# A change to a kernel

A Trainium2 kernel in raw Bass. Each change is traced through the code before it is run; then its result is given, and at the end why.

## The inputs

From the reference program:

~~~python
D_MODEL = 1024
BATCH = 1
SEQ = 256
DEPTH = 1
CHUNK = 64
Q_BLOCK = 128
RET_HEADS = 4
RET_HEAD_DIM = 128
RET_WIDTH = RET_HEADS * RET_HEAD_DIM
FOX_HEADS = 8
FOX_HEAD_DIM = 64
FOX_WIDTH = FOX_HEADS * FOX_HEAD_DIM
MIX_WIDTH = RET_WIDTH + FOX_WIDTH
IN_PROJ_WIDTH = 4 * RET_WIDTH + 3 * FOX_WIDTH + FOX_HEADS
ROPE_BASE = 10000.0
N_EXPERTS = 32
TOP_K = 4
D_FF = D_MODEL
SWIGLU_ALPHA = 1.702
SWIGLU_LIMIT = 7.0
EXPERT_BLOCK = 256
RMS_EPS = 1e-5
GN_EPS = 1e-5
kernel_name = "hybrid_retention_fox_moe_block"
_drawn_inputs = setup_inputs
def setup_inputs(seed: int = 0) -> dict:
    key = jax.random.key(seed)
    ks = jax.random.split(key, 14)
    f32 = jnp.float32
    x = jax.random.normal(ks[0], (BATCH, SEQ, D_MODEL), f32)
    norm_mix_g = 1.0 + 0.02 * jax.random.normal(ks[1], (DEPTH, D_MODEL), f32)
    w_in = jax.random.normal(ks[2], (DEPTH, D_MODEL, IN_PROJ_WIDTH), f32) * D_MODEL ** -0.5
    b_forget = jax.random.uniform(ks[3], (DEPTH, FOX_HEADS), f32, minval=1.0, maxval=6.0)
    w_out = jax.random.normal(ks[4], (DEPTH, MIX_WIDTH, D_MODEL), f32) * MIX_WIDTH ** -0.5
    norm_ffn_g = 1.0 + 0.02 * jax.random.normal(ks[5], (DEPTH, D_MODEL), f32)
    w_router = jax.random.normal(ks[6], (DEPTH, D_MODEL, N_EXPERTS), f32) * D_MODEL ** -0.5
    b_router = 0.01 * jax.random.normal(ks[7], (DEPTH, N_EXPERTS), f32)
    w_exp_in = jax.random.normal(ks[8], (DEPTH, N_EXPERTS, D_MODEL, 2 * D_FF), f32) * D_MODEL ** -0.5
    b_exp_in = 0.01 * jax.random.normal(ks[9], (DEPTH, N_EXPERTS, 2 * D_FF), f32)
    w_exp_out = jax.random.normal(ks[10], (DEPTH, N_EXPERTS, D_FF, D_MODEL), f32) * D_FF ** -0.5
    b_exp_out = 0.01 * jax.random.normal(ks[11], (DEPTH, N_EXPERTS, D_MODEL), f32)
    norm_final_g = 1.0 + 0.02 * jax.random.normal(ks[12], (D_MODEL,), f32)
    return {"x": x, "norm_mix_g": norm_mix_g, "w_in": w_in, "b_forget": b_forget,
            "w_out": w_out, "norm_ffn_g": norm_ffn_g, "w_router": w_router,
            "b_router": b_router, "w_exp_in": w_exp_in, "b_exp_in": b_exp_in,
            "w_exp_out": w_exp_out, "b_exp_out": b_exp_out, "norm_final_g": norm_final_g}
def setup_inputs(seed=0):
    import zlib
    import numpy as np
    out = dict(_drawn_inputs(seed))
    spreads = {}
    factors = {'b_exp_in': 8.0, 'b_exp_out': 8.0, 'norm_final_g': 2.886}
    for name, (base, spread) in spreads.items():
        noise = np.random.default_rng([zlib.crc32(name.encode()), seed]).standard_normal(out[name].shape)
        drawn = base * np.exp(spread * noise) if base else spread * noise
        out[name] = __import__('jax').numpy.asarray(drawn.astype(out[name].dtype))
    for name, factor in factors.items():
        out[name] = (out[name] * factor).astype(out[name].dtype)
    return out
~~~

## The kernel

This version passes the check below. Parts that the changes do not touch are left out, as marked.

~~~python
from contextlib import ExitStack
import numpy as np
import concourse.bass as bass
from concourse import mybir
F32 = mybir.dt.float32
BF16 = mybir.dt.bfloat16
I32 = mybir.dt.int32
U32 = mybir.dt.uint32
ALU = mybir.AluOpType
ACT = mybir.ActivationFunctionType
AX = mybir.AxisListType
P = 128
SEQ, DM = 256, 1024
TT = SEQ // P
KC = DM // P
NW = 512
RET_HEADS, RET_D = 4, 128
FOX_HEADS, FOX_D = 8, 64
CHUNK = 64
EXPERTS, TOP_K = 32, 4
SLOTS = 64
ROUNDS = SEQ // SLOTS
UNPICKED = 1024.0
RMS_EPS = GN_EPS = 1e-5
LIMIT, ALPHA = 7.0, 1.702
# ... lines 26 to 32 stand in the diff
    CONST_AT[_name] = (_n, _w)
    _n += _w
CONST_W = _n
def constant_table():
    t = np.zeros((P, CONST_W), np.float32)
    def put(name, a):
        at, w = CONST_AT[name]
        t[:a.shape[0], at:at + w] = a.reshape(a.shape[0], w)
# ... lines 41 to 54 left out
    for key0, query0, at, n in ((0, 0, 0, SEQ), (P, P, SEQ, P)):
# ... lines 56 to 61 left out
    ids = np.arange(SLOTS)
    none = np.full(SLOTS, 0.5)
    put("slot_ids", np.broadcast_to(np.concatenate([ids, none, none, ids]), (P, 4 * SLOTS)).astype(np.float32))
    put("expert_ids", np.broadcast_to(np.arange(EXPERTS), (P, EXPERTS)).astype(np.float32))
# ... lines 66 to 71 stand in the diff
    + [("fq0", "act"), ("fq1", "act"), ("fz", "dve"), ("fk0", "act"), ("fk1", "act")]
    + [("fqT0", "dve"), ("fqT1", "dve")]
    + [("rq0", "dve"), ("rq1", "dve"), ("fkT0", "act"), ("fkT1", "act")]
# ... lines 75 to 77 left out
    + [("rqT0", "dve"), ("rqT1", "dve"), ("rkT0", "act"), ("rkT1", "act")]
    + [("rv0", "act"), ("rv1", "act")]
    + [(f"pT{g}", "dve" if g % 2 else "act") for g in range(6)]
# ... lines 81 to 92 stand in the diff
          ("fv", 3072, 0), ("rv", 1024, 1), ("rg", 1536, 2)]
FZ_COL = 3584
SLOT_OF = {name: s for name, _, s in CHUNKS}
OUT_ORDER = [4, 5, 6, 7, 0, 1, 2, 3]
ARENA = {
# ... lines 98 to 101 left out
    "rqT": (12288, 1024), "rkT": (13312, 1024),
    "rv": (14336, 1024), "rg": (15360, 1024), "augq": (14336, 1024), "augk": (15360, 1024),
    "eg": (16384, 1024), "on": (17408, 1024),
# ... lines 105 to 111 stand in the diff
}
ARENA_W = 19968
ROOT_COLS = [slice(0, 2), slice(2, 6), slice(6, 10), slice(10, 11), slice(11, 12), slice(12, 14)]
RING_W2 = KC * 2 * DM
RING_W = RING_W2 + KC * DM
def build(nc, x, norm_mix_g, w_in, b_forget, w_out, norm_ffn_g, w_router, b_router,
          w_exp_in, b_exp_in, w_exp_out, b_exp_out, norm_final_g, table, out):
    with ExitStack() as ctx:
        def sb(name, shape, dt=F32):
            return ctx.enter_context(nc.sbuf_tensor(name, shape, dt))
        def sem(name):
            return ctx.enter_context(nc.semaphore(name))
        ring = sb("ring", [P, RING_W])
        arena = sb("arena", [P, ARENA_W])
        const = sb("const", [P, CONST_W])
# ... lines 127 to 134 stand in the diff
        causal_h = sb("causal_h", [P, P], BF16)
        b_fox = sb("b_fox", [FOX_HEADS, 1])
        w_rt = sb("w_rt", [P, KC, EXPERTS])
        b_rt = sb("b_rt", [P, EXPERTS])
        ss = sb("ss", [P, 2 * TT])
        negmax = sb("negmax", [P, TT * FOX_HEADS])
        psum_p = sb("psum_p", [P, TT * FOX_HEADS])
        rsum_p = sb("rsum_p", [P, TT * FOX_HEADS])
        stats = sb("stats", [P, RET_HEADS, 6])
        mv = sb("mv", [P, RET_HEADS, 2])
        root_of = sb("root_of", [P, 14])
# ... lines 146 to 151 stand in the diff
        gate4 = sb("gate4", [P, TT, TOP_K])
        gsum = sb("gsum", [P, TT])
        negtop = sb("negtop", [P, TT])
        picked = sb("picked", [P, TT, EXPERTS], BF16)
# ... lines 156 to 158 left out
        most = sb("most", [1, 1], I32)
        sel = sb("sel", [P, TT, SLOTS], BF16)
        sel_row = sb("sel_row", [3 * EXPERTS, SLOTS], BF16)
        psum = ctx.enter_context(nc.psum_tensor("psum", [P, BANKS, NW], F32))
        def area(name, *shape):
            at, w = ARENA[name]
            v = arena[:, at:at + w]
            if len(shape) == 2:
                v = v.rearrange("p (a b) -> p a b", a=shape[0])
            if len(shape) == 3:
                v = v.rearrange("p (a b c) -> p a b c", a=shape[0], b=shape[1])
            return v
        def c(name):
            at, w = CONST_AT[name]
            return const[:, at:at + w]
# ... lines 174 to 180 stand in the diff
        rq, rk, rv, rg, eg, on = (area(n, TT, NW) for n in ("rq", "rk", "rv", "rg", "eg", "on"))
        fqT, fkTe, fkTo = (area(n, 4, SEQ) for n in ("fqT", "fkTe", "fkTo"))
        rqT, rkT = (area(n, RET_HEADS, SEQ) for n in ("rqT", "rkT"))
        rot = area("rot", 2, NW)
        rsc = area("rsc", RET_HEADS, 384)
        augq, augk = (area(n).bitcast(BF16).rearrange("p (h t) -> p h t", h=FOX_HEADS) for n in ("augq", "augk"))
        zwork = area("zwork", 7, SEQ)
        z_parts = area("z_parts").bitcast(BF16)[0:FOX_HEADS, :].rearrange("p (s t) -> p s t", s=6)
        onehot, gated = (area(n).rearrange("p (t j e) -> p t j e", t=TT, j=TOP_K) for n in ("onehot", "gated"))
# ... lines 190 to 196 stand in the diff
        bias, bias_rest = area("bias"), area("bias_rest")
        bias_rows, bias_part = area("bias_rows").bitcast(BF16), area("bias_part").bitcast(BF16)
        xT = area("xT", KC, SLOTS)
        gm, lc, lg, sg, act, y = (area(n) for n in ("gm", "lc", "lg", "sg", "act", "y"))
        actT, cab = area("actT", 4, P), area("cab", 4, P)
        gs = area("gs", TT, 4 * SLOTS)
        result = area("result", TT, DM)
# ... lines 204 to 208 left out
        x_in, const_in, tables_in, gain_in, small_in = ([sem(f"x_in{t}") for t in range(TT)], sem("const_in"),
                                                        sem("tables_in"), sem("gain_in"), sem("small_in"))
        halves_ready = sem("halves_ready")
        chunk_in = {name: sem(f"{name}_in") for name, _, _ in CHUNKS}
        wout_in = [sem(f"wout_in{j}") for j in range(2)]
        bias_in, gains_in, aug_in = sem("bias_in"), sem("gains_in"), sem("aug_in")
        psum_full = sem("psum_full")
        freed = {"act": sem("freed_by_act"), "dve": sem("freed_by_dve")}
        dve_done, act_done = sem("dve_done"), sem("act_done")
        xn_ready, aug_zero, gate_f, neg_f = sem("xn_ready"), sem("aug_zero"), sem("gate_f"), sem("neg_f")
        z_abs, z_ln = sem("z_abs"), sem("z_ln")
# ... lines 220 to 225 stand in the diff
        w1_in = [sem(f"w1_in{k}") for k in range(KC)]
        w2_in = [sem(f"w2_in{k}") for k in range(KC)]
        w1_used, w2_used = sem("w1_used"), sem("w2_used")
        sel_ready, gath_done, xT_ready = sem("sel_ready"), sem("gath_done"), sem("xT_ready")
        row_ready, rows_used = sem("row_ready"), sem("rows_used")
        h_ready, gm_ready, lc_ready, lg_ready, sg_ready, a_ready = (
            sem("h_ready"), sem("gm_ready"), sem("lc_ready"), sem("lg_ready"), sem("sg_ready"), sem("a_ready"))
# ... lines 233 to 239 stand in the diff
        x_dram = x[0].rearrange("(t p) d -> p t d", p=P)
        out_dram = out[0].rearrange("(t p) d -> p t d", p=P)
# ... lines 242 to 259 stand in the diff
        block = ctx.enter_context(nc.Block())
        def rounds(eng, body):
            need = eng.alloc_register(f"need_{eng.engine.name}")
            eng.reg_mov(need, SLOTS)
            with eng.Fori(0, ROUNDS) as r:
                with eng.If(eng.snap(need) > r * SLOTS):
                    body(r)
                    eng.wait_ge(routed, 1)
                    eng.reg_load(need, most[0:1, 0:1])
        @block.sync
        def _(sp):
# ... lines 271 to 273 left out
            for t in range(TT):
                sp.dma_start(acc[:, t, :], x_dram[:, t, :]).then_inc(x_in[t], 16)
# ... lines 276 to 280 left out
            for name, gone in (("fv", "fq1"), ("rv", "fk1"), ("rg", "rq1")):
                sp.wait_ge(psum_full, full(gone))
                load_chunk(name)
            def one_round(r):
                with sp.Fori(0, EXPERTS) as e:
# ... lines 286 to 289 left out
                    for k in range(KC):
                        if k < KC - 1:
                            sp.wait_ge(w2_used, (KC - 1) * i + k + 1)
                        else:
                            sp.wait_ge(psum_full, full("out3"))
                            sp.wait_ge(y_done, i + 1)
                        sp.dma_start(w2[:, k, :], w_exp_out[0, e, k * P:(k + 1) * P, :]).then_inc(w2_in[k], 16)
                for t in range(TT):
                    sp.wait_ge(final_ready, TT * r + t + 1)
                    sp.dma_start(out_dram[:, t, :], result[:, t, :]).then_inc(stored, 16)
# ... lines 300 to 303 left out
        def _(pool):
# ... lines 305 to 316 left out
            pool.wait_ge(psum_full, full("qk5"))
            for s in range(3):
                rows = bias[s * EXPERTS:(s + 1) * EXPERTS, :]
                pool.dma_start(rows[:, 0:2 * DM], b_exp_in[0]).then_inc(bias_in, 16)
                pool.dma_start(rows[:, 2 * DM:3 * DM], b_exp_out[0]).then_inc(bias_in, 16)
            n = 3 * EXPERTS
            pool.wait_ge(bias_in, 16 * 6)
            pool.wait_ge(psum_full, full("rs3"))
            nc.gpsimd.tensor_copy(bias_part[0:n, :], bias[0:n, :]).then_inc(pool_done, 1)
            pool.wait_ge(pool_done, 1)
            nc.gpsimd.tensor_tensor(bias_rest[0:n, :], bias[0:n, :], bias_part[0:n, :], ALU.subtract).then_inc(pool_done, 1)
            pool.wait_ge(psum_full, full("rg1"))
            pool.dma_start(area("g_ffn"), norm_ffn_g[0:1, :].to_broadcast([P, DM])).then_inc(gains_in, 16)
            pool.dma_start(area("g_final"), norm_final_g.rearrange("(a d) -> a d", a=1).to_broadcast([P, DM])) \
                .then_inc(gains_in, 16)
            pool.wait_ge(psum_full, full("pv1"))
# ... lines 333 to 343 stand in the diff
        def _(pe):
            mm = nc.tensor.matmul
            for first in (cT_done, rows_used, y_done):
                pe.sem_inc(first, 1)
            def transposes(name, pieces):
                for j, piece in enumerate(pieces):
                    ins = nc.tensor.transpose(bank(name)[:, j * P:(j + 1) * P], piece, ident)
                ins.then_inc(psum_full, 1)
            def project(name):
                pe.wait_ge(chunk_in[name], 16)
                for t in range(TT):
                    free_bank(pe, f"{name}{t}")
                    for k in range(KC):
                        ins = mm(bank(f"{name}{t}"), uT[:, k, t * P:(t + 1) * P], chunk_ap(name)[:, k, :],
# ... lines 358 to 365 stand in the diff
            pe.wait_ge(freed["act"], drained("uT2"))
            pe.wait_ge(freed["dve"], drained("uT3"))
# ... lines 368 to 371 left out
            ins.then_inc(psum_full, 1)
            project("fk")
            pe.wait_ge(freed["act"], drained("fq1"))
# ... lines 375 to 378 left out
            pe.wait_ge(freed["act"], drained("fk1"))
# ... lines 380 to 383 left out
            pe.wait_ge(freed["dve"], drained("fqT1"))
            pe.wait_ge(freed["act"], drained("fkT1"))
# ... lines 386 to 388 left out
            for g, (t, h0, nh, keys) in enumerate(QK_GROUPS):
# ... lines 390 to 398 left out
                ins.then_inc(psum_full, 1)
# ... lines 400 to 406 left out
            pe.wait_ge(psum_full, full("fv1"))
# ... lines 408 to 414 left out
            pe.wait_ge(freed["dve"], drained("rqT1"))
            pe.wait_ge(freed["act"], drained("rkT1"))
            for h in range(RET_HEADS):
                free_bank(pe, f"rs{h}")
                mm(bank(f"rs{h}")[:, 0:SEQ], rkT[:, h, 0:P], rqT[:, h, :], start=True, stop=True)
                mm(bank(f"rs{h}")[:, SEQ:384], rkT[:, h, P:SEQ], rqT[:, h, P:SEQ], start=True, stop=True) \
                    .then_inc(psum_full, 1)
            pe.wait_ge(psum_full, full("rv1"))
            pe.sem_inc(w1_used, 2)
            project("rg")
            pe.wait_ge(freed["act"], drained("pT4"))
            pe.wait_ge(freed["dve"], drained("pT5"))
            for g in range(2):
# ... lines 428 to 437 left out
                ins.then_inc(psum_full, 1)
            pe.wait_ge(psum_full, full("rg1"))
            pe.sem_inc(w1_used, 4)
            pe.wait_ge(freed["dve"], drained("rs3"))
            pe.wait_ge(freed["act"], drained("rv1"))
            for t in range(TT):
# ... lines 444 to 452 left out
                ins.then_inc(psum_full, 1)
            def out_chunk(j, t):
                for n in range(2):
                    ins = mm(bank(f"out{2 * t + n}"), mixT[:, OUT_ORDER[j], t * P:(t + 1) * P],
                             w2[:, j, n * NW:(n + 1) * NW], start=(j == 0), stop=(j == KC - 1))
                    if j == KC - 1:
                        ins.then_inc(psum_full, 1)
# ... lines 460 to 462 left out
            pe.wait_ge(freed["act"], drained("pv1"))
# ... lines 464 to 467 left out
            for t in range(TT):
                pe.wait_ge(ron_ready, t + 1)
                free_bank(pe, f"rT{t}")
                transposes(f"rT{t}", [on[:, t, h * P:(h + 1) * P] for h in range(RET_HEADS)])
            pe.wait_ge(freed["act"], drained("rT1"))
# ... lines 473 to 495 stand in the diff
            pos = bank("pos")
            mm(pos[:, 0:32], before_h[:, :], picked[:, 0, :], start=True, stop=True)
            mm(pos[:, 32:64], ones_h[:, :], picked[:, 0, :], start=True, stop=False)
            mm(pos[:, 32:64], before_h[:, :], picked[:, 1, :], start=False, stop=True)
            mm(pos[:, 64:96], ones_h[:, :], picked[:, 0, :], start=True, stop=False)
            mm(pos[:, 64:96], ones_h[:, :], picked[:, 1, :], start=False, stop=True).then_inc(psum_full, 1)
# ... lines 502 to 510 left out
            def combine(t):
                for half in range(2):
                    ins = mm(psum[:, CB + half, :], cab[:, 2 * half + t, :], y, start=True, stop=True)
                ins.then_inc(comb_done, 1)
            def one_round(r):
                g0 = r * (EXPERTS + 1)
# ... lines 517 to 523 stand in the diff
                    pe.wait_ge(xT_ready, g + 1)
                    pe.wait_ge(lc_ready, i + 1)
                    for k in range(KC):
# ... lines 527 to 573 left out
                pe.wait_ge(y_ready, (r + 1) * EXPERTS + 1)
                pe.wait_ge(cab_ready, (r + 1) * EXPERTS + r + 1)
                pe.wait_ge(comb_added, 2 * (g0 + EXPERTS) + 1)
# ... lines 577 to 587 stand in the diff
                eng.dma_start(b_fox[:, :], b_forget[0].rearrange("(p a) -> p a", a=1)).then_inc(small_in, 16)
            eng.dma_start(w_rt[:, :, :], w_router[0].rearrange("(k p) e -> p k e", p=P)).then_inc(small_in, 16)
            eng.dma_start(b_rt[:, :], b_router[0:1, :].to_broadcast([P, EXPERTS])).then_inc(small_in, 16)
            eng.dma_start(const[:, 4 * P:], table[:, 4 * P:]).then_inc(tables_in, 16)
            act_i = nc.scalar.activation
            def copy(o, i, scale=1.0):
                return act_i(o, i, ACT.Copy, scale=scale)
            eng.wait_ge(x_in[0], 16)
            act_i(xn[:, 0, :], acc[:, 0, :], ACT.Square, accum_out=ss[:, 0:1]).then_inc(sq_done, 1)
            def square_roots(event):
                cols = ROOT_COLS[event]
                eng.wait_ge(root_ready, event + 1)
                act_i(root_sqrt[:, cols], root_of[:, cols], ACT.Sqrt).then_inc(seed_ready, 1)
            square_roots(0)
            def scaled_uT(name, g):
# ... lines 603 to 609 stand in the diff
                copy(o, i, scale).then_inc(freed["act"], 1)
# ... lines 611 to 617 stand in the diff
            for t in range(TT):
                read(f"fq{t}", fq[:, t, :], bank(f"fq{t}"), scale=FOX_D ** -0.5)
            z_neg, z_exp, z_log = zwork[0:FOX_HEADS, 1, :], zwork[0:FOX_HEADS, 2, :], zwork[0:FOX_HEADS, 3, :]
            eng.wait_ge(z_abs, 1)
            act_i(z_exp, z_neg, ACT.Exp).then_inc(act_done, 1)
            eng.wait_ge(act_done, 1)
            act_i(z_log, z_exp, ACT.Ln, bias=1.0).then_inc(z_ln, 1)
            for t in range(TT):
                read(f"fk{t}", fk[:, t, :], bank(f"fk{t}"))
            for t in range(TT):
                eng.wait_ge(psum_full, full(f"fkT{t}"))
                cols = slice(t * P, (t + 1) * P)
                copy(fkTe[0:FOX_D, :, cols], four(f"fkT{t}")[0:FOX_D, :, :])
                copy(fkTo[FOX_D:P, :, cols], four(f"fkT{t}")[FOX_D:P, :, :]).then_inc(freed["act"], 1)
            for g, (t, h0, nh, keys) in enumerate(QK_GROUPS):
# ... lines 633 to 638 left out
                ins.then_inc(freed["act"], 1)
# ... lines 640 to 651 left out
            for t in range(TT):
                eng.wait_ge(psum_full, full(f"rg{t}"))
                act_i(eg[:, t, :], bank(f"rg{t}"), ACT.Exp, scale=-1.0)
                copy(rg[:, t, :], bank(f"rg{t}")).then_inc(freed["act"], 1)
            for g in range(2):
                read(f"pv{g}", mixT[:, 4 + 2 * g:6 + 2 * g, :], bank(f"pv{g}").rearrange("p (j t) -> p j t", j=2))
            for t in range(TT):
# ... lines 659 to 672 stand in the diff
                      accum_out=gsum[:, t:t + 1]).then_inc(gexp_ready, 1)
            def read_xT():
                copy(xT[:, :, :], psum[:, XT, :].rearrange("p (k s) -> p k s", k=KC)).then_inc(xT_ready, 1)
            def one_round(r):
# ... lines 677 to 679 left out
                with eng.Fori(0, EXPERTS) as e:
# ... lines 681 to 683 left out
                    act_i(sg, gm, ACT.Sigmoid, scale=ALPHA).then_inc(sg_ready, 1)
# ... lines 685 to 687 left out
                    copy(actT[:, :, :], psum[:, AT, :].rearrange("p (j q) -> p j q", j=4)).then_inc(actT_ready, 1)
                    eng.wait_ge(cT_done, i + 2)
                    eng.wait_ge(comb_done, 2 * g + 2)
                    copy(cab[:, :, :], psum[:, CT, :].rearrange("p (j q) -> p j q", j=4)).then_inc(cab_ready, 1)
                    eng.wait_ge(y_done, i + 2)
                    copy(y, psum[:, Y, :]).then_inc(y_ready, 1)
                eng.wait_ge(comb_added, 2 * (g0 + EXPERTS) + 2)
                act_i(result[:, 0, :], acc[:, 0, :], ACT.Square, accum_out=ss[:, 0:1]).then_inc(final_sq, 1)
                eng.wait_ge(final_w, r + 1)
                act_i(root_sqrt[:, ROOT_COLS[5]], root_of[:, ROOT_COLS[5]], ACT.Sqrt).then_inc(final_seed, 1)
            rounds(eng, one_round)
        @block.vector
        def _(dve):
# ... lines 701 to 704 left out
            def then(ins):
                steps[0] += 1
                ins.then_inc(dve_done, 1)
                dve.wait_ge(dve_done, steps[0])
            def inverse_roots(event, square, scale, eps):
# ... lines 710 to 713 left out
                v.tensor_scalar(w, square, scale, eps, ALU.mult, ALU.add).then_inc(root_ready, 1)
# ... lines 715 to 725 left out
            dve.wait_ge(sq_done, 1)
            inverse_roots(0, ss[:, 0:TT], 1.0 / DM, RMS_EPS)
            for t in range(TT):
                v.tensor_scalar(xn[:, t, :], acc[:, t, :], inv_root[:, t:t + 1], None, ALU.mult).then_inc(xn_ready, 1)
            dve.wait_ge(freed["act"], drained("gT"))
            for name, g in (("uT1", 1), ("uT3", 3)):
# ... lines 732 to 742 stand in the diff
            v.scalar_tensor_tensor(out=zneg, in0=zb, scalar=-1.0, in1=zb, op0=ALU.mult, op1=ALU.min).then_inc(z_abs, 1)
            dve.wait_ge(z_ln, 1)
            then(v.scalar_tensor_tensor(out=zls, in0=zb, scalar=0.0, in1=zlog, op0=ALU.min, op1=ALU.subtract))
# ... lines 746 to 751 left out
            v.tensor_tensor(z_parts[:, 2, :], znf, z_parts[:, 1, :], ALU.subtract).then_inc(gate_f, 1)
            dve.wait_ge(gate_f, 1)
            v.tensor_scalar(z_parts[:, 3:6, :], z_parts[:, 0:3, :], -1.0, None, ALU.mult).then_inc(neg_f, 1)
            def four(name):
                return bank(name).rearrange("p (j t) -> p j t", j=4)
            def read(name, o, i):
                dve.wait_ge(psum_full, full(name))
                v.tensor_copy(o, i).then_inc(freed["dve"], 1)
            for t in range(TT):
                read(f"fqT{t}", fqT[:, :, t * P:(t + 1) * P], four(f"fqT{t}"))
            def rotate(name, dst, t):
                dve.wait_ge(psum_full, full(name))
                src = bank(name).rearrange("p (h a j) -> p h a j", h=RET_HEADS, a=2)
                part = rot[:, 0, :].rearrange("p (h a j) -> p h a j", h=RET_HEADS, a=2)
# ... lines 766 to 770 left out
                v.tensor_tensor(turn[:, :, 1, :], src[:, :, 0, :], sin[:, t:t + 1, :].to_broadcast(shape), ALU.mult) \
                    .then_inc(freed["dve"], 1)
                dve.wait_ge(freed["dve"], drained(name))
                then(v.tensor_tensor(dst[:, t, :], rot[:, 0, :], rot[:, 1, :], ALU.add))
            dve.wait_ge(tables_in, 16)
# ... lines 776 to 779 left out
            for g, (t, h0, nh, keys) in enumerate(QK_GROUPS):
                dve.wait_ge(psum_full, full(f"qk{g}"))
                col = t * FOX_HEADS + h0
                v.tensor_reduce(negmax[:, col:col + nh], bank(f"qk{g}").rearrange("p (h s) -> p h s", h=nh),
                                AX.X, ALU.max, negate=True).then_inc(max_ready, 1)
            for g, (t, h0, nh, keys) in enumerate(QK_GROUPS):
                dve.wait_ge(freed["act"], drained(f"qk{g}"))
# ... lines 787 to 790 left out
                scale = rsum_p[:, col:col + nh].rearrange("p (h a) -> p h a", a=1).to_broadcast([P, nh, keys])
                v.tensor_tensor(tile, tile, scale, ALU.mult).then_inc(p_norm, 1)
# ... lines 793 to 798 left out
            for h in range(RET_HEADS):
                dve.wait_ge(psum_full, full(f"rs{h}"))
                v.tensor_tensor(rsc[:, h, :], bank(f"rs{h}")[:, 0:384], decay[:, h, :], ALU.mult) \
                    .then_inc(freed["dve"], 1)
            dve.wait_ge(freed["act"], drained("rg1"))
# ... lines 804 to 806 left out
            for t in range(TT):
                dve.wait_ge(psum_full, full(f"ro{t}"))
# ... lines 809 to 816 left out
                for h in range(RET_HEADS):
                    ins = v.tensor_scalar(on[:, t, h * P:(h + 1) * P], tile[:, h, :], mv[:, h, 0:1],
                                          inv_root[:, ROOT_COLS[1 + t].start + h:ROOT_COLS[1 + t].start + h + 1], ALU.subtract, ALU.mult)
# ... lines 820 to 826 stand in the diff
                    dve.wait_ge(psum_full, full(f"out{g}"))
                    cols = slice(n * NW, (n + 1) * NW)
# ... lines 829 to 849 stand in the diff
                shape = [P, TOP_K, EXPERTS]
                then(v.tensor_tensor(onehot[:, t, :, :], expert_ids.rearrange("p (a e) -> p a e", a=1).to_broadcast(shape),
                                     top_i[:, t, 0:TOP_K].rearrange("p (j a) -> p j a", a=1).to_broadcast(shape),
                                     ALU.is_equal))
                v.tensor_reduce(picked[:, t, :], onehot[:, t, :, :].rearrange("p j e -> p e j"), AX.X, ALU.max) \
                    .then_inc(picked_ready, 1)
# ... lines 856 to 880 stand in the diff
                for t in range(TT):
                    then(v.tensor_scalar(gate4[:, t, :], gate4[:, t, :], gsum[:, t:t + 1], None, ALU.mult))
                    then(v.tensor_tensor(gated[:, t, :, :], onehot[:, t, :, :],
                                         gate4[:, t, :].rearrange("p (j a) -> p j a", a=1).to_broadcast(shape), ALU.mult))
                    then(v.tensor_reduce(gates[:, t, :], gated[:, t, :, :].rearrange("p j e -> p e j"), AX.X, ALU.add))
# ... lines 886 to 889 left out
            def add_combined(t):
                v.tensor_tensor(acc[:, t, :], acc[:, t, :], psum[:, CB:CB + 2, :].rearrange("p b n -> p (b n)"),
                                ALU.add).then_inc(comb_added, 1)
            def one_round(r):
                g0 = r * (EXPERTS + 1)
                with dve.If(r > 0):
                    v.tensor_scalar(slot_of[:, :, :], slot_of[:, :, :], float(SLOTS), None, ALU.subtract).then_inc(moved, 1)
# ... lines 897 to 899 left out
                with dve.Fori(0, EXPERTS) as e:
# ... lines 901 to 910 left out
                    v.tensor_scalar(sel_row[:, :], ones[0:3 * EXPERTS, 0:SLOTS], piece_row[0:3 * EXPERTS, bass.ds(e, 1)],
                                    None, ALU.mult).then_inc(row_ready, 1)
                    dve.wait_ge(h_ready, i + 1)
                    v.tensor_scalar(gm, psum[:, H0, :], LIMIT, None, ALU.min).then_inc(gm_ready, 1)
                    v.tensor_scalar(lc, psum[:, H1, :], LIMIT, -LIMIT, ALU.min, ALU.max).then_inc(lc_ready, 1)
# ... lines 916 to 920 left out
                    v.tensor_tensor(act, lg, sg, ALU.mult).then_inc(a_ready, 1)
# ... lines 922 to 930 left out
                v.tensor_tensor_reduce(result[:, 1, :], acc[:, 1, :], acc[:, 1, :], 1.0, 0.0,
                                       ALU.mult, ALU.add, ss[:, 1:2]).then_inc(final_step, 1)
                dve.wait_ge(final_step, 6 * r + 1)
                dve.wait_ge(final_sq, r + 1)
                v.tensor_scalar(w, ss[:, 0:TT], 1.0 / DM, RMS_EPS, ALU.mult, ALU.add).then_inc(final_w, 1)
# ... lines 936 to 938 left out
                v.tensor_tensor(t_, root, root, ALU.mult).then_inc(final_step, 1)
                dve.wait_ge(final_step, 6 * r + 3)
                v.tensor_tensor(t_, t_, w, ALU.mult).then_inc(final_step, 1)
                dve.wait_ge(final_step, 6 * r + 4)
                v.tensor_scalar(t_, t_, -0.5, 1.5, ALU.mult, ALU.add).then_inc(final_step, 1)
                dve.wait_ge(final_step, 6 * r + 5)
                v.tensor_tensor(root, root, t_, ALU.mult).then_inc(final_step, 1)
                dve.wait_ge(final_step, 6 * r + 6)
                for t in range(TT):
                    col = cols.start + t
# ... lines 949 to 955 stand in the diff
        "w_exp_in", "b_exp_in", "w_exp_out", "b_exp_out", "norm_final_g"]
def kernel(**inputs):
# ... lines 958 to 971 left out
~~~

## The check

Each version is built for the chip and then run in the instruction-level simulator with its race detector on. The run must end, and the outputs must be finite and agree with the reference within bounds. A version can fail by a data race, a semaphore race, a deadlock, NaN or inf, wrong values, a read of memory that it has not written, or a refusal by the build. The simulator fills memory that was never written with NaN and refuses most reads of bytes that still belong to an earlier tile. The race detector takes semaphore waits and drains, with what follows from them, as order. Queue order serves between TensorE's matmuls and transposes, except in the row-tile case below; on another engine it does not order a compute instruction's write after an earlier compute instruction's read, whatever the distance. It also counts as data races, when nothing orders them, two engines on one PSUM bank and 32-partition quadrant, reads included; two matmuls from different row tiles of one tiling mode into one bank and quadrant; and two Pool instructions in which different Q7 cores both read or both write the same 16 partitions, the cores being counted from each operand's start partition. A wait on an engine's compute instruction covers its earlier compute instructions. Most reads of SBUF or PSUM bytes last written under another tensor's name are refused, padding included.

## Change 1, to the kernel above

~~~diff
--- before.py
+++ after.py
@@ -26,7 +26,8 @@
 MASKED = -1e30
 CONST_COLS = [("ident", P), ("before", P), ("ones", P), ("causal", P), ("cos", TT * 64),
               ("sin", TT * 64), ("negsin", TT * 64), ("decay", RET_HEADS * 384),
-              ("slot_ids", 4 * SLOTS), ("expert_ids", EXPERTS), ("piece_row", EXPERTS + 2)]
+              ("slot_ids", 4 * SLOTS), ("expert_ids", EXPERTS), ("piece_row", EXPERTS + 2),
+              ("stack", EXPERTS)]
 CONST_AT = {}
 _n = 0
 for _name, _w in CONST_COLS:
@@ -66,6 +67,7 @@
     rows = np.zeros((P, EXPERTS + 2), np.float32)
     rows[:3 * EXPERTS, :EXPERTS] = np.tile(np.eye(EXPERTS), (3, 1))
     put("piece_row", rows)
+    put("stack", np.tile(np.eye(EXPERTS), (P // EXPERTS, 1)).astype(np.float32))
     return t
 GROUPS = (
     [("gT", "act"), ("uT0", "act"), ("uT1", "dve"), ("uT2", "act"), ("uT3", "dve")]
@@ -81,12 +83,17 @@
     + [(f"rs{h}", "dve") for h in range(RET_HEADS)]
     + [("rg0", "act"), ("rg1", "act"), ("pv0", "act"), ("pv1", "act")]
     + [("ro0", "dve"), ("ro1", "dve"), ("rT0", "act"), ("rT1", "act")]
-    + [(f"out{g}", "dve") for g in range(4)]
-    + [("vT00", "act"), ("vT01", "act"), ("logits0", "dve")]
-    + [("vT10", "act"), ("vT11", "dve"), ("logits1", "dve"), ("pos", "dve")]
+    + [("out0", "dve"), ("out1", "dve"), ("hT00", "act"), ("hT01", "act"), ("part0", "act")]
+    + [("out2", "dve"), ("out3", "dve"), ("logits0", "dve")]
+    + [("hT10", "act"), ("hT11", "dve"), ("part1", "act"), ("logits1", "dve"), ("pos", "dve")]
 )
 GROUP_AT = {name: n for n, (name, _) in enumerate(GROUPS)}
 BANKS = 8
+BANK_OF = {name: n % BANKS for name, n in GROUP_AT.items()}
+_b = BANK_OF["ro0"]
+BANK_OF.update({name: (_b + step) % BANKS for name, step in (
+    ("out0", 4), ("out1", 5), ("out2", 6), ("out3", 7), ("hT00", 0), ("hT01", 1), ("part0", 2), ("logits0", 3),
+    ("hT10", 0), ("hT11", 1), ("part1", 2), ("logits1", 4), ("pos", 6))})
 QK_GROUPS = [(0, 0, 4, P), (0, 4, 4, P)] + [(1, 2 * j, 2, SEQ) for j in range(4)]
 PT_GROUPS = [(0, 0, 0), (0, 0, 4), (1, 0, 0), (1, 0, 4), (1, 1, 0), (1, 1, 4)]
 CHUNKS = [("fq", 2048, 0), ("fk", 2560, 1), ("rq", 0, 2), ("rk", 512, 3),
@@ -105,7 +112,7 @@
     "rot": (18432, 1024), "rsc": (18432, 1536),
     "g_ffn": (0, 1024), "g_final": (1024, 1024),
     "bias": (8192, 3072), "bias_rest": (2048, 3072), "bias_rows": (11264, 1536), "bias_part": (12800, 1536),
-    "u": (5120, 2048), "u_rest": (2048, 2048), "u_parts": (16384, 3072), "vT": (14336, 2048),
+    "u": (5120, 2048), "u_rest": (9216, 2048), "u_parts": (16384, 3072), "hT": (14336, 2048),
     "xT": (8192, 512), "gm": (8704, 512), "lc": (9216, 512), "lg": (9728, 512), "sg": (10240, 512),
     "act": (10752, 512), "actT": (4096, 512), "cab": (4608, 512), "gs": (7168, 512), "y": (7680, 512),
     "onehot": (12800, 256), "gated": (13056, 256), "result": (5120, 2048),
@@ -127,8 +134,8 @@
         acc = sb("acc", [P, TT, DM])
         mixT = sb("mixT", [P, KC, SEQ])
         w_z = sb("w_z", [P, KC, FOX_HEADS])
-        g_rows = sb("g_rows", [KC, P])
-        g_mix = sb("g_mix", [P, KC])
+        g_rows = sb("g_rows", [2 * KC, P])
+        g_cols = sb("g_cols", [P, 2 * KC])
         ident_h = sb("ident_h", [P, P], BF16)
         before_h = sb("before_h", [P, P], BF16)
         ones_h = sb("ones_h", [P, P], BF16)
@@ -146,6 +153,7 @@
         inv_root = sb("inv_root", [P, 14])
         root_t = sb("root_t", [P, 14])
         root_sqrt = sb("root_sqrt", [P, 14])
+        partial = sb("partial", [P, TT, P])
         logits = sb("logits", [P, TT, EXPERTS])
         top_v = sb("top_v", [P, TT, 8])
         top_i = sb("top_i", [P, TT, 8], U32)
@@ -174,7 +182,7 @@
         ident, before, ones, causal = c("ident"), c("before"), c("ones"), c("causal")
         cos, sin, negsin = (c(n).rearrange("p (t j) -> p t j", t=TT) for n in ("cos", "sin", "negsin"))
         decay = c("decay").rearrange("p (h j) -> p h j", h=RET_HEADS)
-        slot_ids, expert_ids, piece_row = c("slot_ids"), c("expert_ids"), c("piece_row")
+        slot_ids, expert_ids, piece_row, stack = c("slot_ids"), c("expert_ids"), c("piece_row"), c("stack")
         uT = area("uT", KC, SEQ)
         xn = area("xn", TT, DM)
         fq, fk, fv = (area(n, TT, NW) for n in ("fq", "fk", "fv"))
@@ -190,7 +198,7 @@
         p_w, pT_w = area("p"), area("pT")
         pT0 = pT_w[:, 0:2048].rearrange("p (h t) -> p h t", h=FOX_HEADS)
         pT1 = pT_w[:, 2048:3072].rearrange("p (h t) -> p h t", h=FOX_HEADS)
-        vT = area("vT", KC, SEQ)
+        hT = area("hT", KC, SEQ)
         u = area("u", TT, DM)
         u_rest = area("u_rest", TT, DM)
         u_parts = area("u_parts").bitcast(BF16).rearrange("p (s t d) -> p s t d", s=3, t=TT)
@@ -220,6 +228,7 @@
         max_ready, p_ready, p_norm = sem("max_ready"), sem("p_ready"), sem("p_norm")
         fkz = sem("fkz")
         ron_ready, h_done, sq_done = sem("ron_ready"), sem("h_done"), sem("sq_done")
+        rest_ready, parts_ready, split_done = sem("rest_ready"), sem("parts_ready"), sem("split_done")
         u_ready, rows_ready, pool_done = sem("u_ready"), sem("rows_ready"), sem("pool_done")
         topv_ready, gexp_ready, picked_ready, routed = (
             sem("topv_ready"), sem("gexp_ready"), sem("picked_ready"), sem("routed"))
@@ -233,7 +242,9 @@
         aT_done, actT_ready, gs_ready, cT_done, cab_ready = (
             sem("aT_done"), sem("actT_ready"), sem("gs_ready"), sem("cT_done"), sem("cab_ready"))
         y_done, y_ready, comb_done, comb_added = sem("y_done"), sem("y_ready"), sem("comb_done"), sem("comb_added")
+        w_rt_ready = sem("w_rt_ready")
         root_ready, seed_ready = sem("root_ready"), sem("seed_ready")
+        row_moved = sem("row_moved")
         moved, stored, round_stored = sem("moved"), sem("stored"), sem("round_stored")
         final_sq, final_w, final_seed, final_step, final_ready = (
             sem("final_sq"), sem("final_w"), sem("final_seed"), sem("final_step"), sem("final_ready"))
@@ -242,18 +253,18 @@
         w_in_dram = w_in[0].rearrange("(k p) n -> p k n", p=P)
         w_out_dram = w_out[0].rearrange("(k p) n -> p k n", p=P)
         def bank(name):
-            return psum[:, GROUP_AT[name] % BANKS, :]
+            return psum[:, BANK_OF[name], :]
         def drained(name):
             n = GROUP_AT[name]
             return sum(1 for _, e in GROUPS[:n + 1] if e == GROUPS[n][1])
         def full(name):
             return GROUP_AT[name] + 1
         def free_bank(eng, name):
-            n = GROUP_AT[name] - BANKS
-            if n >= 0:
-                before_name, reader = GROUPS[n]
-                eng.wait_ge(freed[reader], drained(before_name))
-        Y = GROUP_AT["pos"] % BANKS
+            for before_name, reader in reversed(GROUPS[:GROUP_AT[name]]):
+                if BANK_OF[before_name] == BANK_OF[name]:
+                    eng.wait_ge(freed[reader], drained(before_name))
+                    break
+        Y = BANK_OF["pos"]
         H0, CB = [b for b in range(0, BANKS, 2) if Y not in (b, b + 1)][:2]
         H1 = H0 + 1
         XT, CT, AT = [b for b in range(BANKS) if b not in (Y, H0, H1, CB, CB + 1)]
@@ -333,11 +344,10 @@
             pool.wait_ge(pool_done, 2)
             nc.gpsimd.memset(y, 0.0).then_inc(pool_done, 1)
             pool.wait_ge(pool_done, 3)
-            nc.gpsimd.tensor_copy(bias_rows[0:EXPERTS, :], bias_part[0:EXPERTS, :]).then_inc(pool_done, 1)
+            pool.dma_start(bias_rows[0:EXPERTS, :], bias_part[0:EXPERTS, :]).then_inc(row_moved, 16)
+            nc.gpsimd.tensor_copy(bias_part[EXPERTS:n, :], bias_rest[EXPERTS:n, :]).then_inc(pool_done, 1)
             pool.wait_ge(pool_done, 4)
-            nc.gpsimd.tensor_copy(bias_part[0:n, :], bias_rest[0:n, :]).then_inc(pool_done, 1)
-            pool.wait_ge(pool_done, 5)
-            nc.gpsimd.tensor_copy(bias_rows[EXPERTS:2 * EXPERTS, :], bias_part[EXPERTS:2 * EXPERTS, :]).then_inc(rows_ready, 1)
+            pool.dma_start(bias_rows[EXPERTS:2 * EXPERTS, :], bias_part[EXPERTS:2 * EXPERTS, :]).then_inc(row_moved, 16)
             nc.gpsimd.tensor_tensor(bias_rows[2 * EXPERTS:n, :], bias_rest[2 * EXPERTS:n, :],
                                     bias_part[2 * EXPERTS:n, :], ALU.subtract).then_inc(rows_ready, 1)
         @block.tensor
@@ -358,8 +368,8 @@
                                  start=(k == 0), stop=(k == KC - 1))
                     ins.then_inc(psum_full, 1)
             pe.wait_ge(const_in, 16)
-            pe.wait_ge(gain_in, 16)
-            nc.tensor.transpose(bank("gT")[:, 0:KC], g_rows[:, :], ident[0:KC, 0:KC]).then_inc(psum_full, 1)
+            pe.wait_ge(gain_in, 32)
+            nc.tensor.transpose(bank("gT")[:, 0:2 * KC], g_rows[:, :], ident[0:2 * KC, 0:2 * KC]).then_inc(psum_full, 1)
             pe.wait_ge(xn_ready, TT)
             for g in range(4):
                 transposes(f"uT{g}", [xn[:, t, k * P:(k + 1) * P] for k in (2 * g, 2 * g + 1) for t in range(TT)])
@@ -473,23 +483,39 @@
             pe.wait_ge(wout_in[1], 16)
             for j in range(4, KC):
                 out_chunk(j, 0)
+            def turn_h(t):
+                pe.wait_ge(h_done, t + 1)
+                for g in range(2):
+                    free_bank(pe, f"hT{t}{g}")
+                    transposes(f"hT{t}{g}", [acc[:, t, k * P:(k + 1) * P] for k in range(4 * g, 4 * g + 4)])
+            def part_logits(t):
+                free_bank(pe, f"part{t}")
+                for k in range(KC):
+                    if k % 4 == 0:
+                        name = f"hT{t}{k // 4}"
+                        pe.wait_ge(freed[GROUPS[GROUP_AT[name]][1]], drained(name))
+                    at = (k % 4) * EXPERTS
+                    ins = mm(bank(f"part{t}")[at:at + EXPERTS, 0:P], w_rt[:, k, :], hT[:, k, t * P:(t + 1) * P],
+                             start=(k < 4), stop=(k >= 4), tile_position=(0, at))
+                ins.then_inc(psum_full, 1)
+            def sum_logits(t):
+                pe.wait_ge(freed["act"], drained(f"part{t}"))
+                free_bank(pe, f"logits{t}")
+                mm(bank(f"logits{t}")[:, 0:EXPERTS], partial[:, t, :], stack, start=True, stop=True).then_inc(psum_full, 1)
+            pe.wait_ge(w_rt_ready, 1)
+            pe.wait_ge(tables_in, 16)
             for j in range(4, KC):
                 ins = out_chunk(j, 1)
                 if j < KC - 1:
                     ins.then_inc(w2_used, 1)
-            for t in range(TT):
-                pe.wait_ge(u_ready, t + 1)
-                for g in range(2):
-                    free_bank(pe, f"vT{t}{g}")
-                    transposes(f"vT{t}{g}", [u[:, t, k * P:(k + 1) * P] for k in range(4 * g, 4 * g + 4)])
-                free_bank(pe, f"logits{t}")
-                for k in range(KC):
-                    if k % 4 == 0:
-                        name = f"vT{t}{k // 4}"
-                        pe.wait_ge(freed[GROUPS[GROUP_AT[name]][1]], drained(name))
-                    ins = mm(bank(f"logits{t}")[:, 0:EXPERTS], vT[:, k, t * P:(t + 1) * P],
-                             w_rt[:, k, :], start=(k == 0), stop=(k == KC - 1))
-                ins.then_inc(psum_full, 1)
+                if j == KC - 3:
+                    turn_h(0)
+                if j == KC - 2:
+                    part_logits(0)
+            sum_logits(0)
+            turn_h(1)
+            part_logits(1)
+            sum_logits(1)
             pe.wait_ge(halves_ready, 4)
             pe.wait_ge(picked_ready, 2)
             free_bank(pe, "pos")
@@ -517,7 +543,8 @@
                 pe.wait_ge(sel_ready, g0 + 1)
                 gather()
                 pe.wait_ge(routed, 1)
-                pe.wait_ge(rows_ready, 2)
+                pe.wait_ge(rows_ready, 1)
+                pe.wait_ge(row_moved, 32)
                 with pe.Fori(0, EXPERTS) as e:
                     i = r * EXPERTS + e
                     g = r * (EXPERTS + 1) + e
@@ -577,11 +604,14 @@
                 combine(0)
                 pe.wait_ge(comb_added, 2 * (g0 + EXPERTS) + 2)
                 combine(1)
+            pe.wait_ge(parts_ready, 3)
+            pe.wait_ge(split_done, TT)
             rounds(pe, one_round)
         @block.scalar
         def _(eng):
             eng.sem_inc(y_ready, 1)
-            eng.dma_start(g_rows[:, :], norm_mix_g[0].rearrange("(k p) -> k p", p=P)).then_inc(gain_in, 16)
+            for j, gain in enumerate((norm_mix_g, norm_ffn_g)):
+                eng.dma_start(g_rows[j * KC:(j + 1) * KC, :], gain[0].rearrange("(k p) -> k p", p=P)).then_inc(gain_in, 16)
             eng.dma_start(const[:, 0:4 * P], table[:, 0:4 * P]).then_inc(const_in, 16)
             eng.dma_start(w_z[:, :, :], w_in_dram[:, :, FZ_COL:FZ_COL + FOX_HEADS]).then_inc(small_in, 16)
             with nc.allow_non_contiguous_dma(reason="eight words"):
@@ -603,7 +633,7 @@
                 eng.wait_ge(psum_full, full(name))
                 for j in range(2):
                     k = 2 * g + j
-                    ins = copy(uT[:, k, :], bank(name)[:, j * SEQ:(j + 1) * SEQ], scale=g_mix[:, k:k + 1])
+                    ins = copy(uT[:, k, :], bank(name)[:, j * SEQ:(j + 1) * SEQ], scale=g_cols[:, k:k + 1])
                 ins.then_inc(freed["act"], 1)
             def read(name, o, i, scale=1.0):
                 eng.wait_ge(psum_full, full(name))
@@ -611,7 +641,7 @@
             def four(name):
                 return bank(name).rearrange("p (j t) -> p j t", j=4)
             eng.wait_ge(psum_full, full("gT"))
-            copy(g_mix[:, :], bank("gT")[:, 0:KC]).then_inc(freed["act"], 1)
+            copy(g_cols[:, :], bank("gT")[:, 0:2 * KC]).then_inc(freed["act"], 1)
             eng.wait_ge(freed["act"], drained("gT"))
             scaled_uT("uT0", 0)
             scaled_uT("uT2", 2)
@@ -659,14 +689,29 @@
                 square_roots(1 + t)
             for t in range(TT):
                 read(f"rT{t}", mixT[:, 0:RET_HEADS, t * P:(t + 1) * P], four(f"rT{t}"))
-            for t in range(TT):
+            def square_h(t):
                 eng.wait_ge(h_done, t + 1)
-                act_i(area("u", TT, DM)[:, t, :], acc[:, t, :], ACT.Square,
-                      accum_out=ss[:, TT + t:TT + t + 1]).then_inc(sq_done, 1)
-                square_roots(3 + t)
-            for name in ("vT00", "vT01", "vT10"):
+                act_i(u[:, t, :], acc[:, t, :], ACT.Square, accum_out=ss[:, TT + t:TT + t + 1]).then_inc(sq_done, 1)
+            def read_hT(name):
                 t, g = int(name[2]), int(name[3])
-                read(name, vT[:, 4 * g:4 * g + 4, t * P:(t + 1) * P], four(name))
+                read(name, hT[:, 4 * g:4 * g + 4, t * P:(t + 1) * P], four(name))
+            def read_part(t):
+                read(f"part{t}", partial[:, t, :], bank(f"part{t}")[:, 0:P])
+            square_h(0)
+            square_roots(3)
+            read_hT("hT00")
+            read_hT("hT01")
+            eng.wait_ge(rest_ready, 1)
+            copy(u_parts[:, 1, 0, :], u_rest[:, 0, :]).then_inc(parts_ready, 1)
+            read_part(0)
+            square_h(1)
+            read_hT("hT10")
+            square_roots(4)
+            read_part(1)
+            eng.wait_ge(u_ready, TT)
+            copy(u_parts[:, 0, 1, :], u[:, 1, :]).then_inc(parts_ready, 1)
+            eng.wait_ge(rest_ready, 2)
+            copy(u_parts[:, 1, 1, :], u_rest[:, 1, :]).then_inc(parts_ready, 1)
             for t in range(TT):
                 eng.wait_ge(topv_ready, t + 1)
                 act_i(gate4[:, t, :], top_v[:, t, 0:TOP_K], ACT.Exp, bias=negtop[:, t:t + 1],
@@ -732,11 +777,14 @@
                 dve.wait_ge(psum_full, full(name))
                 for j in range(2):
                     k = 2 * g + j
-                    ins = v.tensor_scalar(uT[:, k, :], bank(name)[:, j * SEQ:(j + 1) * SEQ], g_mix[:, k:k + 1],
+                    ins = v.tensor_scalar(uT[:, k, :], bank(name)[:, j * SEQ:(j + 1) * SEQ], g_cols[:, k:k + 1],
                                           None, ALU.mult)
                 ins.then_inc(freed["dve"], 1)
             zb, zneg, zlog, zls, zf, znf = (zwork[0:FOX_HEADS, j, :] for j in (0, 1, 3, 4, 5, 6))
             dve.wait_ge(small_in, 16 * 4)
+            v.tensor_tensor(w_rt[:, :, :], w_rt[:, :, :],
+                            g_cols[:, KC:2 * KC].rearrange("p (k a) -> p k a", a=1).to_broadcast([P, KC, EXPERTS]),
+                            ALU.mult).then_inc(w_rt_ready, 1)
             dve.wait_ge(psum_full, full("fz"))
             v.tensor_scalar(zb, bank("fz")[0:FOX_HEADS, 0:SEQ], b_fox[:, 0:1], None, ALU.add).then_inc(freed["dve"], 1)
             dve.wait_ge(freed["dve"], drained("fz"))
@@ -820,7 +868,6 @@
                 ins.then_inc(freed["dve"], 1)
                 dve.wait_ge(freed["dve"], drained(f"ro{t}"))
                 v.tensor_tensor(on[:, t, :], on[:, t, :], rg[:, t, :], ALU.mult).then_inc(ron_ready, 1)
-            uf, rest = area("u", TT, DM), area("u_rest", TT, DM)
             def add_mix(t):
                 for n in range(2):
                     g = 2 * t + n
@@ -829,21 +876,25 @@
                     v.tensor_tensor(acc[:, t, cols], acc[:, t, cols], bank(f"out{g}"), ALU.add).then_inc(freed["dve"], 1)
                 dve.wait_ge(freed["dve"], drained(f"out{2 * t + 1}"))
                 dve.sem_inc(h_done, 1)
-            def norm_h(t):
+            def h_roots(t):
                 dve.wait_ge(sq_done, 2 + t)
                 inverse_roots(3 + t, ss[:, TT + t:TT + t + 1], 1.0 / DM, RMS_EPS)
+            def norm_h(t):
                 v.scalar_tensor_tensor(out=u[:, t, :], in0=acc[:, t, :], scalar=inv_root[:, ROOT_COLS[3 + t]],
                                        in1=area("g_ffn"), op0=ALU.mult, op1=ALU.mult).then_inc(u_ready, 1)
                 dve.wait_ge(u_ready, t + 1)
-            def split_u(t, n):
-                left = uf[:, t, :] if n == 0 else rest[:, t, :]
-                then(v.tensor_copy(u_parts[:, n, t, :], left))
-                out_ = rest[:, t, :] if n == 0 else u_parts[:, 2, t, :]
-                then(v.tensor_tensor(out_, left, u_parts[:, n, t, :], ALU.subtract))
+            def u_less_part0(t):
+                v.tensor_tensor(u_rest[:, t, :], u[:, t, :], u_parts[:, 0, t, :], ALU.subtract).then_inc(rest_ready, 1)
+                dve.wait_ge(rest_ready, t + 1)
+            def last_part(t):
+                v.tensor_tensor(u_parts[:, 2, t, :], u_rest[:, t, :], u_parts[:, 1, t, :], ALU.subtract) \
+                    .then_inc(split_done, 1)
             def pick(t):
                 name = f"logits{t}"
                 dve.wait_ge(psum_full, full(name))
-                v.tensor_tensor(logits[:, t, :], bank(name)[:, 0:EXPERTS], b_rt[:, :], ALU.add).then_inc(freed["dve"], 1)
+                v.scalar_tensor_tensor(out=logits[:, t, :], in0=bank(name)[:, 0:EXPERTS],
+                                       scalar=inv_root[:, ROOT_COLS[3 + t]], in1=b_rt[:, :],
+                                       op0=ALU.mult, op1=ALU.add).then_inc(freed["dve"], 1)
                 dve.wait_ge(freed["dve"], drained(name))
                 then(v.max(top_v[:, t, :], logits[:, t, :]))
                 then(v.max_index(top_i[:, t, :], top_v[:, t, :], logits[:, t, :]))
@@ -856,25 +907,24 @@
                 v.tensor_scalar(negtop[:, t:t + 1], top_v[:, t, 0:1], -1.0, None, ALU.mult).then_inc(topv_ready, 1)
             dve.wait_ge(gains_in, 32)
             add_mix(0)
+            h_roots(0)
             norm_h(0)
-            dve.wait_ge(rows_ready, 2)
-            split_u(0, 0)
+            then(v.tensor_copy(u_parts[:, 0, 0, :], u[:, 0, :]))
+            dve.wait_ge(pool_done, 2)
+            u_less_part0(0)
             add_mix(1)
-            split_u(0, 1)
+            pick(0)
+            read("hT11", hT[:, 4:8, P:SEQ], four("hT11"))
+            h_roots(1)
+            pick(1)
             norm_h(1)
-            split_u(1, 0)
-            pick(0)
-            read("vT11", vT[:, 4:8, P:SEQ], four("vT11"))
-            split_u(1, 1)
-            pick(1)
             dve.wait_ge(picked_ready, TT)
             then(v.tensor_scalar(unpicked[:, :, :], picked[:, :, :], UNPICKED, UNPICKED, ALU.mult, ALU.subtract))
             dve.wait_ge(psum_full, full("pos"))
             pos = bank("pos")
             then(v.tensor_tensor(slot_of[:, :, 0:EXPERTS], pos[:, 0:64].rearrange("p (t e) -> p t e", t=TT),
                                  unpicked[:, :, :], ALU.add))
-            def count_and_gates():
-                v.tensor_reduce(most[0:1, 0:1], pos[0:1, 64:96], AX.X, ALU.max).then_inc(routed, 1)
+            def gates_by_expert():
                 dve.wait_ge(gexp_ready, TT)
                 then(v.reciprocal(gsum[:, :], gsum[:, :]))
                 shape = [P, TOP_K, EXPERTS]
@@ -949,7 +999,13 @@
                     v.scalar_tensor_tensor(out=result[:, t, :], in0=acc[:, t, :], scalar=inv_root[:, col:col + 1],
                                            in1=area("g_final"), op0=ALU.mult, op1=ALU.mult).then_inc(final_ready, 1)
             select(0)
-            count_and_gates()
+            v.tensor_reduce(most[0:1, 0:1], pos[0:1, 64:96], AX.X, ALU.max).then_inc(routed, 1)
+            dve.wait_ge(parts_ready, 2)
+            u_less_part0(1)
+            last_part(0)
+            dve.wait_ge(parts_ready, 3)
+            last_part(1)
+            gates_by_expert()
             rounds(dve, one_round)
 DVE_ROTATED = 16
 _INS = ["x", "norm_mix_g", "w_in", "b_forget", "w_out", "norm_ffn_g", "w_router", "b_router",
~~~

### Trace

1. The hunks, in order.
 - CONST_COLS gains "stack" (32 columns), a tiled eye(32).
 - GROUPS: out0, out1, hT00, hT01, part0, out2, out3, logits0, hT10, hT11, part1, logits1, pos. BANK_OF overrides the banks from ro0's.
 - ARENA: u_rest moves to 9216..11264; hT takes vT's place.
 - g_rows becomes [16,128], g_cols [128,16]; partial is new (1 KiB per partition).
 - New semaphores: rest_ready, parts_ready, split_done, w_rt_ready, row_moved.
 - free_bank searches back for the bank's last user.
 - Pool: two bias copies become DMAs.
 - PE: router logits are computed from raw h in four column tiles, then summed by `stack`.
 - ACT and DVE: splits and order rearranged; DVE scales w_rt.

2. Banks. Counting GROUPS needs the left-out lines 75 to 77, so banks are taken relative to b = bank of ro0. ro1 = b+1, rT0 = b+2, rT1 = b+3, out0..3 = b+4..b+7. The predecessors of out0..3 are rs/rg/pv groups by modulo, searched by name. hT00 = b (ro0), hT01 = b+1 (ro1), part0 = b+2 (rT0), logits0 = b+3 (rT1), hT10 = b (hT00), hT11 = b+1 (hT01), part1 = b+2 (part0), logits1 = b+4 (out0), pos = b+6 (out2). Each has its free_bank. Does out_chunk call free_bank for out2 and out3? Lines 460 to 467 are left out; out0..3 keep consecutive numbers after rT1, hence the same banks as modulo gave before, and the names in the lookup give the same predecessors. Pos was modulo: old order put pos ten groups after out0+... namely out0 at b+4, so pos index b+4+10 = b+14, bank b+6. Y is unchanged.

3. PSUM counting order. psum_full is incremented by PE in program order, so it must match GROUPS. PE: out_chunk(j,0) for j=4..7 gives out0, out1 at j=7. Then j=4 of t=1; j=5 (KC-3) then turn_h(0): hT00, hT01; j=6 then part_logits(0): part0; j=7 gives out2, out3; then sum_logits(0): logits0; turn_h(1): hT10, hT11; part1; logits1; pos. That is the GROUPS order. The freed counters: act reads hT00, hT01, part0, hT10, part1; dve reads out0, out1, out2, out3, logits0, hT11, logits1, pos. DVE code: add_mix(0), add_mix(1), pick(0), read hT11, pick(1). ACT code: hT00, hT01, part0, hT10, part1. Both match. The pos increment of psum_full lies outside the diff.

4. Does `out_chunk(j, 1)` return its instruction? `ins = out_chunk(j, 1)` existed before. At j=7 its instructions already increment psum_full. w2_used still gets its three increments there.

5. Accumulation groups. out2/out3 (b+6, b+7) stay open while hT00 and part0 write b, b+1, b+2; different banks, so no cleared bits. part0: k=0..3 start=True at partition offsets 0, 32, 64, 96, k=4..7 stop. Output [32,128] at partitions at..at+32, each its own quadrant. start clears the bank only over the written quadrant, as the Trainium skill's PSUM page states. K is 128 rows, M=32 columns, `tile_position=(0, at)`: a column tile with one row tile, so no row-tile conflict. lhsT = w_rt[:, k, :] is [128,32]; rhs hT [128,128]; out [32,128] fits. Would the tile be accepted without a tile size? The column matches the output start, as the TensorE page requires.

6. Sum: partial[:, t, :] is [128 (4 quadrant × 32 experts), 128 tokens]; as lhsT it gives out[token, e] = Σ_p partial[p,token] stack[p,e], with stack[p,e] = 1 for p%32 == e. Result [128,32]. Right. Scale: logits = inv_root·Σ h·(g_ffn·w) + b. g_cols column KC+k at partition p is norm_ffn_g[k*128+p]: g_rows rows 8..16 hold it, transposed by a 16x16 identity. w_rt layout "(k p) e -> p k e" agrees. Finite and the same in algebra.

7. Who orders w_rt and g_cols? DVE waits small_in 64, and earlier `freed["act"]` ≥ drained("gT") which orders g_cols. small_in has four 16s, all needed, so w_rt landed. PE waits w_rt_ready 1 and tables_in 16 (const columns from 512 on, `stack` included). g_rows: two DMAs, gain_in 32 is the full count. DVE operand: in1 broadcast over a last dim, step 0, fine. Does the DVE scaling precede the fz read safely? It writes only w_rt. The ops before with g_cols are reads.

8. hT area 14336..16384: overlaps rv, rg/augk. Formerly vT was written after u_ready, which followed out0..3 and so everything. Now ACT's read_hT("hT00") follows full("hT00"), whose PE transposes waited h_done 1. DVE's h_done 1 follows add_mix(0), after on (ron_ready 2), the last rg read. rv was read by PE in ro matmuls, before psum_full of hT00. rg's DVE reads precede h_done on DVE, and h_done is an unattached `dve.sem_inc`; but it follows the wait on freed dve for out1, which covers earlier DVE instructions. Safe.

9. u at 5120..7168: square_h writes u[:,0] as scratch after h_done 1. What lies there earlier is the same as before. norm_h(0) overwrites u[:,0] after sq_done 3 through h_roots. square_h(1) writes u[:,1] and norm_h(1) follows h_roots(1). PE no longer reads u. Pool's bias_rest occupies 2048..5120, clear of u; `result` writes u's place at round end.

10. u_rest now 9216..11264: within bias (8192..11264). Pool reads bias in tensor_tensor for bias_rest (pool_done 2) and DVE waits pool_done 2 before u_less_part0(0). Bias DMA writes ended before. After that Pool touches bias_rest, bias_part 12800..14336, bias_rows 11264..12800, y 7680..8192: none in 9216..11264. Later the rounds reuse it: lc, lg (DVE) and sg (ACT), act. gm 8704..9216 does not overlap. lc at 9216..9728 is u_rest[:,0], lg to 10240, sg 10240..10752 and act. Readers of u_rest: ACT copies (parts_ready 2 or 3) and DVE last_part; DVE waits parts_ready 3 before its rounds. sg by ACT writes over u_rest[:,1], read by DVE's last_part(1): ACT's sigmoid waits gm_ready, DVE later in order than last_part. h_ready needs PE, which waits split_done 2, so last_part has completed. xT at 8192..8704 is written by ACT, not u_rest. Old bias there is read by Pool under pool_done 2, ordered as before or by parts.

11. u_parts 16384..19456 overlaps eg, on, rot, rsc. u_parts[:,0,0] is bf16 1024 = 512 words at 16384 (eg); t=1 at 16896; part 1: 17408..18432 (on); part 2: 18432..19456 (rsc). ACT writes parts[1,0] into 17408..17920, which is on[:,0,:]. on is read by PE transposes rT0, rT1; DVE's on writes precede. ACT read rT0 and rT1 itself first (psum_full waits), so PE is done. DVE's tensor_copy into eg place (16384..16896): eg is written by ACT and read by DVE before ron; fine. rsc read by PE for ro, done well before out0. parts[0,1] by ACT at 16896..17408 (eg[:,1]): eg readers are DVE, before u_ready 2. Ordered.

12. u_parts completeness. parts_ready on ACT: (1,0), (0,1), (1,1) gives 3. DVE: rest_ready 1 after u_less_part0(0); ACT copies; DVE waits parts_ready 2 for (0,1), then u_less_part0(1) rest_ready 2, then ACT copies (1,1) to 3. No cycle here: ACT's wait for u_ready 2 comes after read_part(1); DVE's norm_h(1) needs pick(1), needing logits1, which needs part1, read earlier on ACT. h_roots(1) waits sq_done 4 from square_h(1), and the seed from square_roots(4); ACT reaches these after read_part(0) and read_hT("hT10"). hT10 needs turn_h(1) after sum_logits(0); PE's hT10 only needs bank b free and h_done 2. The DVE hT11 read precedes h_roots(1), so no wait crosses. ACT's parts wait then topv_ready: gexp needed by gates_by_expert after; ACT gets rest_ready 2 from DVE after select(0) and routed. DVE's wait for pos: PE needs picked_ready and bank out2. select(0) may wait on something left out; before, it stood in the same order.

13. PE gather in one_round uses u_parts after split_done 2 and parts_ready 3. parts[0,0] by DVE `then`, earlier than split_done on DVE, covered. last_part(0)'s wait for parts (1,0): parts_ready 2 covers it.

14. hT and Pool: bias_part 12800..14336 ends at hT's start. onehot 12800..13056 and gated to 13312 lie in bias_part! DVE's pick(0) writes onehot. Formerly `dve.wait_ge(rows_ready, 2)` preceded pick, covering Pool's reads of bias_part; that wait is removed. What remains is `dve.wait_ge(pool_done, 2)`, which covers Pool's work only up to bias_rest's production.

15. Is there another order? Pool after pool_done 2: memset y, wait pool_done 3, DMA bias_part[0:32] to bias_rows (row_moved), tensor_copy into bias_part[32:96, :], wait 4, DMA, tensor_tensor reading bias_part[64:96]. The bias_part span is 1536 words of bf16, 3072 columns, so onehot's 12800..13056 is its first 512 bf16 columns, on all 128 partitions. DVE writes onehot[:, t] on 128 partitions in pick(0). DVE's waits on the way to it: pool_done 2, out2/out3, logits0. None depends on row_moved, rows_ready or pool_done 4. PE waits rows_ready and row_moved only inside one_round, after pick. The arena is one tensor, so the name rule does not separate them. Does a left-out Pool line 333 to 343 matter? Those start with waits before pool_done 2 and could order Pool, not DVE.

16. So DVE's onehot write and Pool's DMA read, copy write and tensor_tensor read of the same bytes are unordered. The detector goes by order rather than timing, so distance does not excuse it. Does gating of Pool by a later event help? Pool's wait visible at 332 is pv1, then pool_done waits; none waits for DVE's pick to finish.

17. Forecast: the removed rows_ready wait leaves bias_part against onehot open, a data race on every schedule the detector orders by waits. Deadlock and rule refusals found no support; values would otherwise agree.

Verdict before the run: it fails with a data race (chance of passing: 10 in 100).

### Result

The version was refused by the build.

~~~text
AssertionError: TensorCopy input 0 (arena) accesses 64 partitions starting at partition 32; an SBUF/PSUM operand of a non-DMA instruction must start at partition 0 (up to 128 partitions), 64 (up to 64) or 32 or 96 (up to 32)
  line 1025, in kernel: build(nc, *args, o)
  line 314, in build: @block.gpsimd
  line 348, in _: nc.gpsimd.tensor_copy(bias_part[EXPERTS:n, :], bias_rest[EXPERTS:n, :]).then_inc(pool_done, 1)
~~~

## Trying a fix

The build refuses `nc.gpsimd.tensor_copy(bias_part[EXPERTS:n, :], bias_rest[EXPERTS:n, :])`: with EXPERTS = 32 and n = 96 its operands start at partition 32 and span 64 partitions, and the message allows 32 there. The change narrowed a copy that had started at 0. A repair can cover 32 to 63 and 64 to 95 in two legal instructions; starting at 0 again, with no wait for the first DMA, would overwrite rows that the first DMA is still reading. The other narrowed operands, 32 partitions from 64, are legal, and the DMAs here are exempt. Steps 14 to 16 also stand: with the DVE wait on `rows_ready` gone, `pick(0)` writes `onehot` over `bias_part` without order. Waits on `rows_ready` and both `row_moved` increments before `pick(0)` cover every remaining reader and writer.

~~~diff
--- before.py
+++ after.py
@@ -346,6 +346,7 @@
             pool.wait_ge(pool_done, 3)
             pool.dma_start(bias_rows[0:EXPERTS, :], bias_part[0:EXPERTS, :]).then_inc(row_moved, 16)
-            nc.gpsimd.tensor_copy(bias_part[EXPERTS:n, :], bias_rest[EXPERTS:n, :]).then_inc(pool_done, 1)
-            pool.wait_ge(pool_done, 4)
+            nc.gpsimd.tensor_copy(bias_part[EXPERTS:2 * EXPERTS, :], bias_rest[EXPERTS:2 * EXPERTS, :]).then_inc(pool_done, 1)
+            nc.gpsimd.tensor_copy(bias_part[2 * EXPERTS:n, :], bias_rest[2 * EXPERTS:n, :]).then_inc(pool_done, 1)
+            pool.wait_ge(pool_done, 5)
             pool.dma_start(bias_rows[EXPERTS:2 * EXPERTS, :], bias_part[EXPERTS:2 * EXPERTS, :]).then_inc(row_moved, 16)
             nc.gpsimd.tensor_tensor(bias_rows[2 * EXPERTS:n, :], bias_rest[2 * EXPERTS:n, :],
@@ -914,4 +915,6 @@
             u_less_part0(0)
             add_mix(1)
+            dve.wait_ge(rows_ready, 1)
+            dve.wait_ge(row_moved, 32)
             pick(0)
             read("hT11", hT[:, 4:8, P:SEQ], four("hT11"))
~~~

Both copies now have legal spans and write disjoint partitions, and the wait for 5 counts both before the second DMA and the subtraction. The DVE waits order all uses of `bias_part` before `onehot`. They add no cycle, since Pool's last waits are `pv1` and its own counts. The remaining risk is a second fault behind the refusal, in the column-tiled logits, the moved `u_rest` or a left-out reader; the printed waits show none. Chance of passing: 80 in 100.

The patched version passed the check.

The run confirms that both copies build and that the version passes, though not on a chip. It cures the refusal. No run tested the two DVE waits alone, so the race rests on the printed overlap. They make `pick(0)` wait for Pool's bias work; moving `onehot` and `gated`, which both lie in `bias_part`, clear of it would avoid that. The "other narrowed operands", from 64, are unchanged lines: only the copy was narrowed.

## Why change 1 failed

The rule that decides the case comes from the message: the start partition of a compute operand bounds its count, and the full 128 partitions are open only from 0. Before the change the wide copy started at 0, and the one that started at 32 took `EXPERTS:2 * EXPERTS`, so each slice fitted its start. The output slice of the changed copy has the same shape as its input.

On a chip. The build refuses this version, so no program exists and nothing reaches a chip.

The trace in hindsight. Step 15 met the failing line and wrote it as "tensor_copy into bias_part[32:96, :]", but used it only for ordering. No step tested its start partition and count. Step 17 then wrote that "rule refusals found no support". The kernel's own slices of 32 partitions at 32, and of 96 at 0, showed a legal form for each start.

Steps 14 to 16 named a race of `onehot` over `bias_part`. The printed lines support it, but the build stopped first, so it was not run. The patched version orders the two by its waits before `pick(0)`.

Steps 9 and 12 miscounted `sq_done`. The line `dve.wait_ge(sq_done, 2 + t)` waits for 2 and 3, not 3 and 4; the first Square gives 1 and `square_h` gives 2 and 3. Step 2 said that `out0` to `out3` keep consecutive numbers after `rT1`; in the new `GROUPS`, `hT00`, `hT01` and `part0` stand between `out1` and `out2`, and it is `BANK_OF.update` that keeps their banks. It also named `rs` groups among their predecessors, which are `rg0`, `rg1`, `pv0` and `pv1`. Step 8 said that the old `u_ready` followed `out0` to `out3`; its first count followed only `add_mix(0)`, and PE's program order put the `vT` transposes after the rest. Step 10 tied the copies from `u_rest` to `parts_ready` 2 or 3; they give 1 and 3, as step 12's list shows. Step 15 took Pool's lines 333 to 343 as left out and as starting with waits before `pool_done` 2; the hunk prints them, and the first is the wait for `pool_done` 2 itself. The conclusions drawn in these steps still hold.

To carry over. When a change alters the partition range of a compute instruction's operand, work out its start and count and hold them to the build's rule: up to 128 partitions from 0, up to 64 from 64, up to 32 from 32 or 96, and no other start.
